# A change to a kernel

A Trainium2 kernel in Tile. Each change is traced through the code before it is run; then its result is given, and at the end why.

## The inputs

From the reference program:

~~~python
D_MODEL = 1024
BATCH = 1
SEQ = 512
DEPTH = 2
CHUNK = 64
N_MIXERS = 2
N_CONV_LAYERS = (DEPTH + 1) // 2
N_SSD_LAYERS = DEPTH // 2
N_MOD = 6
EPS = 1e-6
SC_WIDTH = 3
M_EXPAND = 2
M_D_INNER = M_EXPAND * D_MODEL
M_HEAD_DIM = 64
M_N_HEADS = M_D_INNER // M_HEAD_DIM
M_N_GROUPS = 8
M_HEADS_PER_GROUP = M_N_HEADS // M_N_GROUPS
M_D_STATE = 128
M_CONV_WIDTH = 4
M_CONV_DIM = M_D_INNER + 2 * M_N_GROUPS * M_D_STATE
M_IN_DIM = M_D_INNER + M_CONV_DIM + M_N_HEADS
SSD_CHUNK = CHUNK
D_FF = -(-8 * D_MODEL // (3 * 256)) * 256
DEPTH_2 = 1
HEAD_DIM = 64
A_HEADS = 8
A_KV_HEADS = 2
A_WINDOW = 128
B_HEADS = 8
B_KV_GROUPS = 2
CMP_BLOCK = 32
CMP_STRIDE = 16
CMP_HIDDEN = 256
SLC_BLOCK = 64
SLC_TOPK = 16
NSA_WINDOW = 512
NUM_BUCKETS = 32
MAX_DISTANCE = 128
D_FF_2 = 2816
CONV_WIDTH = 3
Q_BLOCK = 128
NEG = -1e30
BIG = 1e30
A_Q_DIM = A_HEADS * HEAD_DIM
A_KV_DIM = A_KV_HEADS * HEAD_DIM
B_Q_DIM = B_HEADS * HEAD_DIM
B_KV_DIM = B_KV_GROUPS * HEAD_DIM
def setup_inputs(seed=0):
    out = dict(first_inputs(seed))
    for name, value in second_inputs(seed + 1).items():
        if name != "x":
            out[name + "_2"] = value
    return out
def setup_inputs(seed=0):
    import zlib
    import numpy as np
    out = dict(_drawn_inputs(seed))
    spreads = {}
    factors = {'m_conv_b': 7.031,
     'm_d': 3.149,
     'm_norm_g': 8.0,
     'norm_mix_2': 8.0,
     'attn_sinks_2': 64.0,
     'cmp_pos_k_2': 8.0,
     'cmp_pos_v_2': 11.042,
     'norm_ffn_2': 4.268,
     'conv_b_2': 8.0}
    for name, (base, spread) in spreads.items():
        noise = np.random.default_rng([zlib.crc32(name.encode()), seed]).standard_normal(out[name].shape)
        drawn = base * np.exp(spread * noise) if base else spread * noise
        out[name] = __import__('jax').numpy.asarray(drawn.astype(out[name].dtype))
    for name, factor in factors.items():
        out[name] = (out[name] * factor).astype(out[name].dtype)
    return out
~~~

## The kernel

This version passes the check below. Parts that the changes do not touch are left out, as marked.

~~~python
import math
from contextlib import ExitStack
import numpy as np
import concourse.bass as bass
import concourse.tile as tile
from concourse import mybir
from concourse._compat import with_exitstack
from concourse.masks import make_identity
import concourse._compat as _compat
def _warn_once_fixed(msg, *args, **kwargs):
    pass
_compat.warn_once_per_call_stack = _warn_once_fixed
# ... lines 13 to 22 left out
OP = mybir.AluOpType
# ... lines 24 to 26 left out
T = 512
# ... lines 28 to 32 left out
class WeightStream:
# ... lines 34 to 38 left out
    def add(self, loads, shape, subs):
        self.items.append({"loads": loads, "shape": shape, "raw": None})
        for s in subs:
            self.subs.append((len(self.items) - 1, s))
    def add_in(self, w, cols, kd=KD, group=128):
        n = sum(c for _, c in cols)
        row = w.shape[-1]
        loads, o = [], 0
        for c0, c in cols:
            loads.append(((slice(None), slice(o, o + c)), dram(w, c0, [[row, 128], [128 * row, kd], [1, c]])))
            o += c
        subs = [(slice(None), slice(j, min(j + group, n))) for j in range(0, n, group)]
        self.add(loads, [kd, n], subs)
    def add_out(self, w, half, k0, nk):
        row = w.shape[-1]
        src = dram(w, k0 * 128 * row + half * 512, [[row, 128], [128 * row, nk], [1, 512]])
        subs = [(slice(j, min(j + 2, nk)), slice(None)) for j in range(0, nk, 2)]
        self.add([((slice(None), slice(None)), src)], [nk, 512], subs)
    def _load(self, upto):
        while self.loaded < min(upto + 1, len(self.items)):
            it = self.items[self.loaded]
            a, b = it["shape"]
            raw = self.pool.tile([128, 2048], F32, name="wraw", bufs=self.rb)
# ... lines 62 to 65 left out
    def _split(self, upto):
        while self.split < min(upto + 1, len(self.subs)):
# ... lines 68 to 71 left out
            h = self.pool.tile([128, 1024], F32R, name="wh", bufs=self.sb)
            l = self.pool.tile([128, 1024], F32R, name="wl", bufs=self.sb)
            h = h[:, :a * b].rearrange("p (a b) -> p a b", b=b)
            l = l[:, :a * b].rearrange("p (a b) -> p a b", b=b)
            self.nc.scalar.activation(h, raw, AF.Copy)
            self.nc.vector.tensor_tensor(l, raw, h.bitcast(F32), OP.subtract)
# ... lines 78 to 84 left out
    def get(self, ahead=None):
        k = self.used
        self.used += 1
        self._split(k + (self.sb - 1 if ahead is None else ahead))
        return self.subs[k][1]
@with_exitstack
def kernel_body(ctx: ExitStack, tc: tile.TileContext, I, out, stop=None):
    nc = tc.nc
    pe, act, dve, pool, sync = nc.tensor, nc.scalar, nc.vector, nc.gpsimd, nc.sync
    const = ctx.enter_context(tc.tile_pool(name="const", bufs=1))
    wpool = ctx.enter_context(tc.tile_pool(name="wpool", bufs=3))
    keep = ctx.enter_context(tc.tile_pool(name="keep", bufs=1))
    phase = {}
    dpool = ctx.enter_context(tc.tile_pool(name="dpool", bufs=1, space=bass.MemoryType.DRAM))
    ctx.enter_context(tc.manual_schedule())
    ws = WeightStream(nc, wpool, 2, 4)
    def ps(name="ps"):
        return phase["psum"][1].tile([128, 512], F32, name=name, bufs=phase["banks"][name])
    def open_pool(key, name, **kw):
        st = ExitStack()
        phase[key] = (st, st.enter_context(tc.tile_pool(name=name, bufs=1, **kw)))
    def open_psum(name, **banks):
        if "psum" in phase:
            close_pool("psum")
        phase["banks"] = banks
        open_pool("psum", name, space=PSUM)
    def close_pool(key):
        phase.pop(key)[0].close()
    def work(shape, name, bufs=1, dt=F32):
        return phase["work"][1].tile(shape, dt, name=name, bufs=bufs)
    def hidden():
        return phase["hid"][1].tile([128, T], F32, name="hid", bufs=phase["nhid"])
    def tmp(name="t512", bufs=None, n=512, dt=F32):
# ... lines 118 to 124 stand in the diff
    nc.gpsimd.memset(ones, 1.0)
    def plan():
        def outw(w, nk):
            for half in range(2):
                for k in range(0, nk, 4):
                    ws.add_out(w, half, k, min(4, nk - k))
        for j in range(4):
            for g in (1, 2, 0):
                ws.add_in(I["a_w_in"], [(g * D + j * 256, 256)])
# ... lines 134 to 151 left out
        for w in (I["cmp_w1_k_2"], I["cmp_w1_v_2"]):
            for k in range(0, 16, 8):
                ws.add([((slice(None), slice(None)), dram(w, k * 128 * 256, [[256, 128], [128 * 256, 8], [1, 256]]))],
# ... lines 155 to 172 left out
    def columns(src, rows, name):
        dst = const.tile([128, rows], F32, name=name)
        r0 = 0
        while r0 < rows:
            n = min(128, rows - r0)
            t = tmp(n=128, name="tcol", bufs=2)
            pool.dma_start(t[:n], dram(src, r0 * 128, [[128, n], [1, 128]]))
            p = ps()
            pe.transpose(p[:, :n], t[:n], ident[:n, :n])
# ... lines 182 to 188 left out
    p0 = ps()
    pe.transpose(p0[:, :8], t8, ident[:8, :8])
# ... lines 191 to 193 left out
    def ada_load(p, kt, bufs=1):
        t = work([128, 2048], "big", bufs)
        (sync if p == 0 else pool).dma_start(t, dram(I["ada_w"], kt * 128 * 12288 + p * 2048, [[12288, 128], [1, 2048]]))
        return t
    def ada_step(p, kt, raw):
        if kt == 0:
            ada_begin(p)
            ada_ps[p] = ps("py")
        for q in range(4):
            pe.matmul(ada_ps[p][32 * q:32 * q + 32, :], c_col[:, kt:kt + 1].to_broadcast([128, 32]),
                      raw[:, q * 512:(q + 1) * 512], start=(kt == 0), stop=(kt == 7),
                      tile_position=(0, 32 * q))
    class Ada:
        def __init__(self, pieces, bufs):
            self.todo = [(p, kt) for p in pieces for kt in range(8)]
            self.bufs, self.ready = bufs, []
            for _ in range(bufs):
# ... lines 211 to 274 left out
    def mean_square(src, n, name="ms"):
        m = col(name, 6)
        junk = keep.tile([128, D + 1], BF16, name="junk")
        act.activation(junk[:, :n], src, AF.Square, scale=1.0 / 32.0, accum_out=m)
        return m
    class Split:
        def __init__(self):
            self.h = [keep.tile([128, 4, T], F32R, name=f"xh{i}") for i in range(2)]
            self.l = [keep.tile([128, 4, T], F32R, name=f"xl{i}") for i in range(2)]
            self.first = []
# ... lines 285 to 289 left out
    def hrow(b):
        if "hrow" not in phase or b % 2 == 0:
            phase["hrow"] = work([128, 2, D], "big", phase["nbig"])
        return phase["hrow"][:, b % 2, :]
    def scale_rows(b, A):
        h = hx[b] = hrow(b)
        if len(A) == 1:
            dve.tensor_tensor(h, x[b][:, :D], A[0], OP.mult)
        else:
            for i in range(2):
                sl = slice(512 * i, 512 * i + 512)
                dve.tensor_tensor(h[:, sl], x[b][:, sl], A[i], OP.mult)
    def diagonal(r):
        d = keep.tile([128, 128], F32, name="diag", bufs=2)
        dve.tensor_scalar(d, ident, r, None, op0=OP.mult)
        return d
    def turn(b, diag, B, X, tag):
        h = hx.pop(b)
        r = []
        for i in range(2):
            p = ps(tag)
            for k in range(4):
                kt = 4 * i + k
                o = p[:, k * 128:(k + 1) * 128]
                if B is not None:
                    lhsT, rhs = B(kt)
                    pe.matmul(o, lhsT, rhs, start=True, stop=False)
                pe.matmul(o, h[:, kt * 128:(kt + 1) * 128], diag, start=(B is None), stop=True)
            p3 = p.rearrange("p (k t) -> p k t", k=4)
            act.activation(X.h[i][:, :, b * 128:(b + 1) * 128], p3, AF.Copy)
            r.append(p3)
        return r
    def low(b, r, X):
        sl = slice(b * 128, (b + 1) * 128)
        for i in range(2):
            dve.tensor_tensor(X.l[i][:, :, sl], r[i], X.h[i][:, :, sl].bitcast(F32), OP.subtract)
    def shift_rows(n):
        t = keep.tile([8, 128], F32, name="shift", bufs=2)
        pool.dma_start(t, dram(mod[0:1, 0:1], n * D, [[128, 8], [1, 128]]))
        return lambda kt: (t, ident[:8, kt:kt + 1].to_broadcast([8, 128]))
    def gemm_in(X, w, p, n=128, nk=KD, o=0):
        wh, wl = w
        for kt in range(nk):
# ... lines 333 to 335 left out
            pe.matmul(p[:n], b, X.H(kt), start=False, stop=(kt == nk - 1))
        return p
    def gemm_half(X, w, p, n, half):
        wh, wl = w
        s = slice(256 * half, 256 * half + 256)
# ... lines 341 to 345 left out
    class First:
        def __init__(self, X, ns):
            self.X, self.ns, self.w, self.p = X, ns, [], []
        def begin(self, upto):
            while len(self.w) < min(upto, len(self.ns)):
                i = len(self.w)
                self.w.append(ws.get(len(self.ns) - 1 - i))
                self.p.append(ps())
                gemm_half(self.X, self.w[i], self.p[i], self.ns[i], 0)
        def end(self):
            for i, n in enumerate(self.ns):
                gemm_half(self.X, self.w[i], self.p[i], n, 1)
                if i < len(self.ns) - 1:
                    ws.prefetch(i + 1)
            self.X.first = list(zip(self.p, self.ns))
    def gx(X, n=128):
        if X.first:
            p, m = X.first.pop(0)
            assert m == n
            return p
        return gemm_in(X, ws.get(), ps(), n=n)
# ... lines 367 to 373 stand in the diff
                    h = work([128, T], "hh", 5, F32R)
                    l = work([128, T], "hl", 5, F32R)
                    act.activation(h, hid[k], AF.Copy)
                    dve.tensor_tensor(l, hid[k], h.bitcast(F32), OP.subtract)
                    parts[k] = (h, l)
            def mm(k, b, wh, wl):
                h, l = parts[k]
                s = slice(b * 128, (b + 1) * 128)
                pe.matmul(banks[b], h[:, s], wh, start=(k == 0), stop=False)
                pe.matmul(banks[b], h[:, s], wl, start=False, stop=False)
                pe.matmul(banks[b], l[:, s], wh, start=False, stop=(k == nk - 1))
            tail = TAIL if half else 2
# ... lines 386 to 388 left out
            for k in range(nk):
                if k % 2 == 0:
                    w = ws.get(2 if half and k > nk - tail else None)
# ... lines 392 to 394 left out
                if k < nk - tail:
                    for b in range(4):
                        mm(k, b, *W[k])
            for b in range(4):
                for k in range(nk - tail, nk):
                    mm(k, b, *W[k])
                (tail_done if half else half_done)(b, banks[b])
    def sublayer_out(hid, nk, G, A, B, first=None, gain=None):
        yg, ss, t, r1, ms, dg, tp = {}, {}, {}, {}, {}, {}, {}
        X = Split() if first else None
        F = First(X, first) if first else None
        def half_done(b, bank):
            if gain is not None:
                xb = x[b][:, :512]
                dve.scalar_tensor_tensor(xb, bank, gain, xb, op0=OP.mult, op1=OP.add)
                return
            m = mean_square(bank, 512)
            ss[b] = col("ss", 4)
            pool.tensor_scalar(ss[b], m, EPS, None, op0=OP.add)
            yg[b] = work([128, 512], "yg", 4)
            dve.tensor_tensor(yg[b], bank, G[:, :512], OP.mult)
        def stats(b, bank):
            if gain is not None:
                t[b] = bank
                return
            m = mean_square(bank, 512)
            t[b] = tmp()
            dve.tensor_tensor(t[b], bank, G[:, 512:], OP.mult)
            v = col("v1", 4)
            pool.tensor_tensor(v, m, ss[b], OP.add)
            r1[b] = rsqrt(v)
        def update(b):
            lo, hi = x[b][:, :512], x[b][:, 512:D]
            if gain is None:
                dve.scalar_tensor_tensor(lo, yg[b], r1[b], lo, op0=OP.mult, op1=OP.add)
            dve.scalar_tensor_tensor(hi, t[b], gain if gain is not None else r1[b], hi, op0=OP.mult, op1=OP.add)
            ms[b] = mean_square(x[b], D + 1)
        def normed(b):
            ms[b] = rsqrt(ms[b])
            if first:
                scale_rows(b, [A])
        def tail_done(b, bank):
            if not first:
                stats(b, bank)
# ... lines 439 to 441 left out
                dve.scalar_tensor_tensor(h, x[b][:, :D], ms[b], A, op0=OP.mult, op1=OP.mult)
                sync.dma_start(dram(out, b * 128 * D, [[D, 128], [1, D]]), h)
                return
            if b > 1:
                tp[b - 2] = turn(b - 2, dg[b - 2], B, X, "ps")
# ... lines 447 to 452 left out
            stats(b, bank)
            if b:
                dg[b - 1] = diagonal(ms[b - 1])
            if b == 3:
# ... lines 457 to 459 left out
                finish_first(X, F, B, dg, tp, lambda: dg.__setitem__(3, diagonal(ms[3])))
        gemm_out(hid, nk, half_done, tail_done)
        return X
    def finish_first(X, F, B, dg, tp, last_diag):
# ... lines 464 to 477 left out
        act.activation(y, src, AF.Identity, bias=bias, scale=taps[-1])
# ... lines 479 to 498 left out
    def finish(xtiles):
        for b in range(4):
            sync.dma_start(dram(out, b * 128 * D, [[D, 128], [1, D]]), xtiles[b][:, :D])
    def swiglu(X, fill=None):
# ... lines 503 to 520 left out
    def ssd(X):
        wp = phase["work"][1]
        G, R, P = 8, 4, 64
# ... lines 524 to 540 left out
        S = [128, 4, 32]
# ... lines 542 to 589 left out
        banks = {}
# ... lines 591 to 636 left out
        def turn_b(g):
# ... lines 638 to 641 left out
            bt = d["bt"] = work([128, 384], "bt")
# ... lines 643 to 656 left out
        def part3(g):
            d = st[g]
            hs = slice(4 * g, 4 * g + 4)
# ... lines 660 to 666 left out
            for c in range(3):
# ... lines 668 to 670 left out
                else:
                    dve.tensor_tensor(S1.rearrange("p (h e) -> p h e", h=R),
                                      states[c].rearrange("p (h e) -> p h e", h=R),
                                      r3(dec)[:, c, hs, None].to_broadcast([128, R, P]), OP.mult)
                    dve.tensor_tensor(S1, S1, pp[c], OP.add)
                states.append(S1)
        def part4(g, j):
            d = st[g]
            p = ps("py")
            for e in range(2):
                h = 2 * j + e
                for c in range(4):
# ... lines 683 to 685 left out
                    if c:
                        pe.matmul(o, d["S"][c][:, 64 * h:64 * h + 64], d["ce"][:, h, cut(c - 1)], start=False, stop=True,
                                  tile_position=(0, 64 * e))
            y = tmp()
            f = 2 * g + j
            dve.scalar_tensor_tensor(y, d[f"x{j}"], dcol[:, f:f + 1], p, op0=OP.mult, op1=OP.add)
            z = d[f"z{j}"]
            dve.tensor_tensor(z, y, z, OP.mult)
            sq = d[f"sq{j}"] = work([128, T], "mm", 2)
            act.activation(sq, z, AF.Square, scale=1.0 / 16.0)
        def part5(g):
            d = st[g]
            p = ps()
# ... lines 699 to 701 left out
            v = col("v4", 2, 4)
            dve.tensor_scalar(v, p[:, :4], EPS, None, op0=OP.add)
            d["r"] = rsqrt(v, 4)
        def part6(g):
            d = st.pop(g)
            p = ps()
            for c in range(4):
                pe.matmul(p[:, cut(c)], d["r"][:, c:c + 1].to_broadcast([128, 128]), ident, start=True, stop=True)
            for j in range(2):
                h = hidden()
                f = 2 * g + j
                dve.scalar_tensor_tensor(h, d[f"z{j}"], mnorm[:, f:f + 1], p, op0=OP.mult, op1=OP.mult)
                hid.append(h)
# ... lines 715 to 755 left out
                part1(g)
        return hid
    def bias_tables():
        oh = work([33, 2048], "onehot")
        pool.dma_start(oh, I["t5_onehot"])
        tab = work([33, 16], "tab")
        last = work([32, 8], "last")
        pool.memset(tab, -1e30)
# ... lines 764 to 779 stand in the diff
                pe.matmul(p[:, 8 * (s - s0):8 * (s - s0) + 8], oh[:, o:o + 128], tab[:, 8:], start=True, stop=True)
            act.activation(cmp_bias[:, :, s0:s0 + n].rearrange("p h s -> p s h"),
                           p[:, :8 * n].rearrange("p (s h) -> p s h", h=8), AF.Copy)
    def attention(X):
        att = phase["att"][1]
        yA = att.tile([128, 4, T], F32, name="yA")
        yB = att.tile([128, 4, T], F32, name="yB")
        def near_bias(k):
            t = work([128, 8, 256], "bias")
            pool.dma_start(t, dram(bias_rep[0:1, 0:1, 0:1], 127 + 8 * k * 384, [[16 * 384 - 1, 128], [384, 8], [1, 256]]))
            return t
# ... lines 791 to 796 stand in the diff
        w2k = work([128, 2, 128], "w2k")
        w2v = work([128, 2, 64], "w2v")
        for e in range(2):
            pool.dma_start(w2k[:, :, 64 * e:64 * e + 64], dram(I["cmp_w2_k_2"], 0, [[64, 128], [64 * 128, 2], [1, 64]]))
        pool.dma_start(w2v, dram(I["cmp_w2_v_2"], 0, [[64, 128], [64 * 128, 2], [1, 64]]))
        val = {}
        def halves(e):
            return slice(64 * e, 64 * e + 64), slice(64 - 64 * e, 128 - 64 * e)
        def q_stack(p):
            r = []
            for e in range(2):
                t = work([128, T], "qs", 8, F32R)
                a, b = halves(e)
                act.activation(t[a], p[a], AF.Copy, scale=0.125)
                dve.scalar_tensor_tensor(t[b], p[a], 0.125, t[a].bitcast(F32), op0=OP.mult, op1=OP.subtract)
                r.append(t)
            return r
        def k_stack(p, n):
            r = []
            for e in range(2):
                h = work([128, T], f"kh{n}", 2, F32R)
                l = work([128, T], f"kl{n}", 2, F32R)
                a, b = halves(e)
                act.activation(h[a], p[a], AF.Copy)
                act.activation(h[b], p[a], AF.Copy)
                dve.tensor_tensor(l[a], p[a], h[a].bitcast(F32), OP.subtract)
                dve.tensor_tensor(l[b], p[a], h[a].bitcast(F32), OP.subtract)
                r.append((h, l))
            return r
        def v_copy(p):
            t = tmp()
            act.activation(t, p, AF.Copy)
            return t
        def v_stack(t, n):
            q = ps()
            for c in range(4):
                pe.transpose(q[:, 128 * c:128 * c + 128], t[:, 128 * c:128 * c + 128], ident)
            v = work([128, 2, 4, 128], f"v{n}", 1, F32R)
            q4 = q.rearrange("p (c g e) -> p g c e", c=4, g=2)
            for g in range(2):
                act.activation(v[:, g, :, :64], q4[:, g], AF.Copy)
                dve.tensor_tensor(v[:, g, :, 64:], q4[:, g], v[:, g, :, :64].bitcast(F32), OP.subtract)
            return v
        def gemm_steps(out, n=128):
            w = ws.get()
            p = ps("pf")
            wh, wl = w
            for kt in range(KD):
                a, b = wh[:, kt, :n], wl[:, kt, :n]
                pe.matmul(p[:n], a, X.H(kt), start=(kt == 0), stop=False)
                pe.matmul(p[:n], a, X.L(kt), start=False, stop=False)
                pe.matmul(p[:n], b, X.H(kt), start=False, stop=(kt == KD - 1))
                yield
            out.append(p)
        def compress_steps(z, pos, key):
            parts = {}
            def prepare(s):
# ... lines 854 to 857 left out
                for g in range(2):
                    a = z[g][:, 8 * s:8 * s + 8]
                    a = bass.AP(tensor=a.tensor, offset=a.offset, ap=[list(a.ap[0]), [2, 4], [16, 31]])
                    dve.tensor_tensor(blk[:, :, g, :31], a, pos[:, 4 * s:4 * s + 4, None].to_broadcast([128, 4, 31]), OP.add)
                b2 = blk.rearrange("p m g c -> p m (g c)")
                act.activation(bh, b2, AF.Copy)
                dve.tensor_tensor(bl, b2, bh.bitcast(F32), OP.subtract)
                parts[s] = bh, bl
            prepare(0)
            yield
            p = ps("pf")
            for s in range(4):
                if s < 3:
                    prepare(s + 1)
                wh, wl = ws.get()
                bh, bl = parts[s]
                for j in range(4):
# ... lines 875 to 878 left out
                    if j % 2:
                        yield
            h = work([128, 256], "blk")[:64]
            act.activation(h, p[:64, :256], AF.Gelu_apprx_tanh)
            yield "next"
            p = ps()
            for j in range(2):
                pe.transpose(p[:, 64 * j:64 * j + 64], h[:, 128 * j:128 * j + 128], ident[:64, :64])
            hT = work([128, 128], "hT")
            act.activation(hT, p[:, :128], AF.Copy)
            yield "next"
            p = ps()
            if key == "kc":
# ... lines 892 to 896 left out
                act.activation(kh, pk, AF.Copy)
                dve.tensor_tensor(kl, pk, kh.bitcast(F32), OP.subtract)
                val[key] = kh, kl
            else:
                vc = work([32, 2, 128], "vc", 1, F32R)
                for g in range(2):
                    for j in range(2):
                        pe.matmul(p[:32, 64 * g:64 * g + 64], hT[:, 64 * j + 32 * g:64 * j + 32 * g + 32], w2v[:, j, :],
                                  start=(j == 0), stop=(j == 1))
                pv = p[:32, :128].rearrange("p (g e) -> p g e", g=2)
                act.activation(vc[:, :, :64], pv, AF.Copy)
                dve.tensor_tensor(vc[:, :, 64:], pv, vc[:, :, :64].bitcast(F32), OP.subtract)
                val[key] = vc
# ... lines 910 to 915 stand in the diff
                z = val["z" + key] = []
                for g in range(2):
                    t = att.tile([128, T], F32, name="ga", bufs=4)
                    a = halves(g)[0]
                    act.activation(t[:64], p[a], AF.Copy)
                    dve.tensor_copy(t[64:, :T - 1], p[a, 1:])
# ... lines 922 to 965 stand in the diff
                r = next(fill, "end")
                if r in ("unit", "end"):
                    return
                n -= 1
        def drain(key):
            while key not in val:
                assert next(fill) != "unit"
        class Unit:
# ... lines 974 to 1054 stand in the diff
                d = self.d = work([128, 4, 128], "wdiag", 2)
                dve.tensor_tensor(d, ident[:, None, :].to_broadcast([128, 4, 128]), z[:, :, None].to_broadcast([128, 4, 128]),
                                  OP.mult)
            def turn(self, c):
# ... lines 1059 to 1093 stand in the diff
            val["qA"] += q_stack(gx(X))
        val["kA"] = k_stack(gx(X), 0)
# ... lines 1096 to 1117 stand in the diff
            self.l = work([128, 4, T], name + "l", 1, F32R)
            act.activation(self.h, y, AF.Copy)
            dve.tensor_tensor(self.l, y, self.h.bitcast(F32), OP.subtract)
        def H(self, kt):
            return self.h[:, kt, :]
        def L(self, kt):
            return self.l[:, kt, :]
    def merge(X, yA, yB, ga):
        YA, YB = Split4(yA, "ya"), Split4(yB, "yb")
        hid = []
        for half in range(2):
            gb = []
            if half:
                ga = ga + []
                for i in range(4):
                    t = work([128, T], "ga2", 4)
                    act.activation(t, gx(X), AF.Sigmoid)
                    ga.append(t)
            for i in range(4):
                t = work([128, T], "gb", 5)
                act.activation(t, gx(X), AF.Sigmoid)
                gb.append(t)
            ua = []
            for i in range(2):
                w = ws.get()
                for o in range(2):
                    a = ga[4 * half + 2 * i + o]
                    if half == 0:
                        act.activation(a, a, AF.Sigmoid)
                    p = gemm_in(YA, w, ps(), nk=4, o=128 * o)
                    dve.tensor_tensor(a, a, p, OP.mult)
                    ua.append(a)
            for i in range(2):
                w = ws.get()
                for o in range(2):
                    k = 2 * i + o
                    p = gemm_in(YB, w, ps(), nk=4, o=128 * o)
                    h = hidden()
                    dve.tensor_tensor(gb[k], gb[k], p, OP.mult)
                    dve.tensor_tensor(h, gb[k], ua[k], OP.add)
                    hid.append(h)
        return hid
    phase["nbig"] = 8
# ... lines 1161 to 1175 left out
    for kt in range(8):
        ada_step(0, kt, raws[kt])
        cols.append(next(params)())
# ... lines 1179 to 1181 left out
    for q in (2, 3):
        p = ps()
        pe.matmul(p, ones[32 * q:32 * q + 1, :], o[32 * q:32 * q + 1, :], start=True, stop=True)
        A.append(p)
    def B(kt):
        q = kt // 4
        return o[32 * q:32 * q + 1, 128 * (kt % 4):128 * (kt % 4) + 128], ones[32 * q:32 * q + 1, :]
    X = Split()
# ... lines 1190 to 1193 left out
    for b in range(4):
        if b < 2:
            tp[b] = turn(b, dg[b], B, X, "py")
# ... lines 1197 to 1199 left out
    finish_first(X, F, B, dg, tp, lambda: None)
# ... lines 1201 to 1205 left out
    phase.update(nhid=8, nbig=2)
# ... lines 1207 to 1210 left out
    def fill_a(k):
        for _ in range(4 * (k + 1) // 3 - 4 * k // 3):
            ada.step()
    for j in range(0, 8, 2):
        k = 3 * (j // 2)
        cs = []
        for _ in range(2):
            p = gx(X)
            t = tmp()
            act.activation(t, p, AF.Copy)
            cs.append(t)
        fill_a(k)
        ys = []
        for i in range(2):
            p = gx(X)
            u = tmp()
            dve.tensor_tensor(u, cs[i], p, OP.mult)
            f = j + i
            ys.append(conv(u, [aconv[:, 8 * k + f:8 * k + f + 1] for k in range(3)], 0.0))
        fill_a(k + 1)
        for i in range(2):
            p = gx(X)
            h = hidden()
            dve.tensor_tensor(h, ys[i], p, OP.mult)
            hid.append(h)
        fill_a(k + 2)
    X = sublayer_out(hid, 8, row("rowG", 2), row("rowA", 4), shift_rows(3), [128] * 4)
    if stop == "s0":
        close_pool("work")
        close_pool("hid")
        finish(x)
# ... lines 1242 to 1245 left out
    phase.update(nhid=KF, nbig=1)
# ... lines 1247 to 1250 left out
    X = sublayer_out(hid, KF, row("rowG", 5), row("rowA", 7), shift_rows(6), [32, 128, 128, 128])
    close_pool("work")
    close_pool("hid")
    if stop == "s1":
        finish(x)
        close_pool("x")
        return close_pool("psum")
    phase["nhid"] = 16
    phase["nbig"] = 1
    open_pool("hid", "h1")
    open_pool("work", "w2")
    phase["ntmp"] = 3
    hid = ssd(X)
    close_pool("work")
    phase["ntmp"] = 4
    open_pool("work", "w3")
    X = sublayer_out(hid, 16, row("rowG", 8), row("rowA", 10), shift_rows(9), [128] * 4)
    close_pool("work")
    close_pool("hid")
    if stop == "s2":
        finish(x)
        close_pool("x")
        return close_pool("psum")
    phase["nhid"] = KF
    open_pool("hid", "h2")
    open_pool("work", "w4")
    hid = swiglu(X)
    X = sublayer_out(hid, KF, row("rowG", 11), bcast("rowA", I["norm_mix_2"], 0), None, [128] * 4)
    close_pool("work")
    close_pool("hid")
    if stop == "s3":
        finish(x)
        close_pool("x")
        return close_pool("psum")
# ... lines 1285 to 1291 stand in the diff
    open_x("x1", saved)
    phase["ntmp"] = 4
    open_pool("hid", "h3", side="right")
    open_pool("work", "w8")
    hid = merge(X, *att)
    close_pool("work")
    close_pool("att")
    open_pool("work", "w6")
    X = sublayer_out(hid, 8, None, bcast("rowA", I["norm_ffn_2"], 0), None, [128] * 4, gain=1.0)
    close_pool("work")
    close_pool("hid")
    if stop == "s4":
        finish(x)
        close_pool("x")
        return close_pool("psum")
    phase["nhid"] = KF
# ... lines 1308 to 1337 left out
def kernel(**inputs):
# ... lines 1339 to 1341 left out
    from concourse import mybir as _mybir
    from concourse.bass_utils import run_bass_kernel_spmd as _run
    nc = _bacc.Bacc("TRN2", target_bir_lowering=False, num_devices=1)
    arrays, args = {}, {}
    for name in _INS + list(_CONSTS):
        a = _np.ascontiguousarray(_CONSTS[name] if name in _CONSTS else inputs[name])
        arrays[f"in_{name}_dram"] = a
        args[name] = nc.dram_tensor(f"in_{name}_dram", a.shape, _mybir.dt.from_np(a.dtype), kind="ExternalInput").ap()
    outs = [nc.dram_tensor(f"out_{i}_dram", s, _mybir.dt.from_np(_np.dtype(d)), kind="ExternalOutput").ap()
            for i, (s, d) in enumerate(_OUTS)]
# ... lines 1352 to 1355 left out
~~~

## The check

Each version is built for the chip and then run in the instruction-level simulator with its race detector on. The run must end, and the outputs must be finite and agree with the reference within bounds. A version can fail by a data race, a semaphore race, a deadlock, NaN or inf, wrong values, a read of memory that it has not written, or a refusal by the build. The simulator fills memory that was never written with NaN and refuses most reads of bytes that still belong to an earlier tile. Tile gives a tile its slot at its first write; tiles of one tag take their slots in the order in which the code first writes them, while other ready work may be reordered; a deadlock over slots is found when the kernel is built.

## Change 1, to the kernel above

~~~diff
--- before.py
+++ after.py
@@ -118,7 +118,7 @@
         return work([128, n], name, bufs or phase.get("ntmp", 4), dt)
     def col(name="c1", bufs=8, n=1):
         return keep.tile([128, n], F32, name=name, bufs=bufs)
-    open_psum("psum0", ps=5, py=2, pf=1)
+    open_psum("psum0", ps=4, py=2, pf=2)
     ident = const.tile([128, 128], F32, name="ident")
     make_identity(nc, ident)
     ones = const.tile([128, 128], F32, name="ones")
@@ -367,7 +367,7 @@
     TAIL = 4
     def gemm_out(hid, nk, half_done, tail_done):
         for half in range(2):
-            banks = [ps(t) for t in (("py", "py", "pf", "ps") if half else ("ps",) * 4)]
+            banks = [ps(t) for t in (("py", "py", "pf", "pf") if half else ("ps",) * 4)]
             parts = {}
             def split(k):
                 if k < nk:
@@ -764,16 +764,15 @@
         pool.dma_start(tab[:32], I["rel_bias_table_2"])
         pool.dma_start(last, dram(I["rel_bias_table_2"], 31 * 16 + 8, [[0, 32], [1, 8]]))
         dve.tensor_tensor(tab[:32, 8:], tab[:32, 8:], last, OP.subtract)
-        rows = work([16, 384], "brows")
         for k in range(2):
-            p = ps()
+            p = ps("pf")
             pe.matmul(p[:8, :384], tab[:, 8 * k:8 * k + 8], oh[:, 1024 + 512 * k:1024 + 512 * k + 384], start=True, stop=True)
             r = work([8, 384], "brow8", 2)
             act.activation(r, p[:8, :384], AF.Copy)
             pool.dma_start(bias_row[8 * k:8 * k + 8, :], r)
         pool.dma_start(bias_rep, dram(bias_row[0:1, 0:1], 0, [[0, 128], [384, 16], [1, 384]]))
         for s0 in range(0, 55, 28):
-            p = ps()
+            p = ps("pf")
             n = min(28, 55 - s0)
             for s in range(s0, s0 + n):
                 o = 512 - 16 * (s - 24) - 31
@@ -791,6 +790,10 @@
         bias = {"a": near_bias(0)}
         sink = work([128, 8], "sink")
         pool.dma_start(sink, dram(I["attn_sinks_2"], 0, [[0, 128], [1, 8]]))
+        nsink = work([128, 8], "nsink")
+        dve.tensor_scalar(nsink, sink, -1.0, None, op0=OP.mult)
+        zero = work([128, 1], "zero")
+        pool.memset(zero, 0.0)
         late = work([128, 1], "late")
         pool.memset(late, 1.0)
         pool.affine_select(late, late, pattern=[[0, 1]], compare_op=OP.is_ge, fill=0.0, base=-31, channel_multiplier=1)
@@ -910,6 +913,9 @@
         ga = []
         def fillers():
             b = []
+            def wait(key, n):
+                while done[key] < n:
+                    yield "unit"
             for key in ("kc", "vc"):
                 yield from gemm_steps(b)
                 p = b.pop()
@@ -922,44 +928,42 @@
                     z.append(t)
             yield from compress_steps(val["zkc"], pos_k, "kc")
             yield from compress_steps(val["zvc"], pos_v, "vc")
-            while now[0] < 3:
-                yield "unit"
-            val["qB"] = []
-            for _ in range(2):
+            for h in range(2):
+                yield from wait("S", 4 + 4 * h)
+                r = []
+                for _ in range(2):
+                    yield from gemm_steps(b)
+                    r += q_stack(b.pop())
+                val[f"qB{h}"] = r
+                if h:
+                    break
                 yield from gemm_steps(b)
-                val["qB"] += q_stack(b.pop())
-            yield from gemm_steps(b)
-            val["ks"] = k_stack(b.pop(), 1)
-            yield from gemm_steps(b)
-            t = v_copy(b.pop())
-            yield from gemm_steps(b, 24)
-            val["vs"] = v_stack(t, 1)
-            t = att.tile([128, T], F32, name="ga", bufs=4)
-            act.activation(t[:24], b.pop()[:24], AF.Sigmoid)
-            yield "next"
-            p = ps()
-            for c in range(4):
-                pe.transpose(p[:, 24 * c:24 * c + 24], t[:24, 128 * c:128 * c + 128], ident[:24, :24])
-            gates = val["gates"] = work([128, 4, 3, 8], "gates")
-            dve.tensor_copy(gates, p[:, :96].rearrange("p (c h b) -> p c b h", c=4, h=8))
-            while now[0] < 7:
-                yield "unit"
-            for _ in range(2):
+                val["ks"] = k_stack(b.pop(), 1)
                 yield from gemm_steps(b)
-                val["qB"] += q_stack(b.pop())
-            val["B"] = True
+                t = v_copy(b.pop())
+                yield from gemm_steps(b, 24)
+                val["vs"] = v_stack(t, 1)
+                t = att.tile([128, T], F32, name="ga", bufs=4)
+                act.activation(t[:24], b.pop()[:24], AF.Sigmoid)
+                yield "next"
+                p = ps()
+                for c in range(4):
+                    pe.transpose(p[:, 24 * c:24 * c + 24], t[:24, 128 * c:128 * c + 128], ident[:24, :24])
+                gates = work([128, 4, 3, 8], "gates")
+                dve.tensor_copy(gates, p[:, :96].rearrange("p (c h b) -> p c b h", c=4, h=8))
+                val["gates"] = gates
             yield from gemm_steps(b)
             val["kw"] = k_stack(b.pop(), 0)
             yield from gemm_steps(b)
             t = v_copy(b.pop())
-            yield "next"
+            yield from wait("V", 14)
             val["vw"] = v_stack(t, 0)
             for _ in range(4):
                 yield from gemm_steps(b)
                 t = att.tile([128, T], F32, name="ga", bufs=4)
                 act.activation(t, b.pop(), AF.Copy)
                 ga.append(t)
-        now = [0]
+        done = {"S": 0, "V": 0}
         fill = fillers()
         def pump(n):
             while n > 0:
@@ -974,81 +978,88 @@
             def __init__(self, kind, g, qb):
                 self.kind, self.g, self.qb = kind, g, qb
                 self.nk = {"a": 256 if qb else 128, "c": 32}.get(kind, 128 * (qb + 1))
+                self.nb = max(1, self.nk // 128)
+                self.per = min(4, 512 // self.nk)
                 self.hs = slice(4 * g, 4 * g + 4)
-            def start(self):
+                self.P = [None] * 4
+                self.t = {}
+                self.banks = 4 // self.per
+            def scores(self, i):
                 g, qb, nk, kind = self.g, self.qb, self.nk, self.kind
-                if kind != "a":
-                    drain("B")
+                if kind == "a":
+                    q = val["qA"]
+                else:
+                    drain(f"qB{g}")
+                    q = val[f"qB{g}"]
                     if "b" not in bias:
                         bias["b"] = near_bias(1)
-                if kind == "w":
-                    drain("vw")
-                q = [t[:, 128 * qb:128 * qb + 128] for t in val["qA" if kind == "a" else "qB"][4 * g:4 * g + 4]]
-                m = self.m = col("m4", 3, 4)
+                q = [t[:, 128 * qb:128 * qb + 128] for t in (q[4 * g:4 * g + 4] if kind == "a" else q)]
+                p = ps()
+                if i == 0:
+                    n = self.n = col("m4", 4, 4)
+                    self.mf = col("mf", 2, 4) if nk > 256 else None
+                n = self.n
                 if kind == "c":
-                    p = ps()
+                    drain("kc")
                     k = val["kc"]
                     for r in range(4):
-                        for i in range(2):
-                            pe.matmul(p[:, 32 * r:32 * r + 32], q[r], k[i][:, g, :], start=(i == 0), stop=(i == 1))
-                    P = self.P = work([128, 4, 32], "Pc", 2)
+                        for j in range(2):
+                            pe.matmul(p[:, 32 * r:32 * r + 32], q[r], k[j][:, g, :], start=(j == 0), stop=(j == 1))
+                    P = work([128, 4, 32], "Pc", 2)
+                    self.P = P
                     s0 = 24 - 8 * qb
                     pool.memset(P[:, :, 31:], -1e30)
                     dve.tensor_tensor(P[:, :, :31], p[:, :128].rearrange("p (r c) -> p r c", r=4)[:, :, :31],
                                       cmp_bias[:, self.hs, s0:s0 + 31], OP.add)
-                    dve.tensor_reduce(m, P, axis=mybir.AxisListType.X, op=OP.max)
-                    dve.tensor_tensor(P, P, m[:, :, None].to_broadcast([128, 4, 32]), OP.subtract)
+                    dve.tensor_reduce(n, P, axis=mybir.AxisListType.X, op=OP.max)
+                    dve.tensor_tensor(P, P, n[:, :, None].to_broadcast([128, 4, 32]), OP.subtract)
                     return
-                ks = val[{"a": "kA", "s": "ks", "w": "kw"}[kind]][g]
+                key = {"a": "kA", "s": "ks", "w": "kw"}[kind]
+                drain(key)
+                ks = val[key][g]
                 bt = bias["a" if kind == "a" else "b"]
-                P = self.P = work([128, 4, T], "P", 2)
                 near = min(nk, 256)
-                far = self.far = nk - near
-                mf = col("mf", 2, 4) if far else None
+                far = nk - near
                 k0 = (qb + 1) * 128 - nk
-                self.s = []
-                per = 512 // nk if nk <= 256 else 1
+                for r in range(self.per * i, self.per * i + self.per):
+                    o = p[:, (r % self.per) * nk:(r % self.per) * nk + nk]
+                    for j in range(2):
+                        pe.matmul(o, q[r], ks[j][:, k0:k0 + nk], start=(j == 0), stop=(j == 1))
+                Pi = work([128, T], "P", 9)
+                for r in range(self.per * i, self.per * i + self.per):
+                    P = self.P[r] = Pi[:, (r % self.per) * nk:(r % self.per) * nk + nk]
+                    o = p[:, (r % self.per) * nk:(r % self.per) * nk + nk]
+                    dve.tensor_tensor_reduce(P[:, far:nk], o[:, far:], bt[:, 4 * g + r, 256 - near:], scale=-1.0,
+                                             scalar=3e38, op0=OP.add, op1=OP.min, accum_out=n[:, r:r + 1])
+                    if far:
+                        dve.tensor_tensor_reduce(P[:, :far], o[:, :far], zero.to_broadcast([128, far]), scale=-1.0,
+                                                 scalar=3e38, op0=OP.add, op1=OP.min, accum_out=self.mf[:, r:r + 1])
+            def exps(self):
+                kind, n, nk = self.kind, self.n, self.nk
+                z = self.z = col("z4", 4, 4)
+                if kind == "c":
+                    act.activation(self.P, self.P, AF.Exp)
+                    return
+                if self.mf is not None:
+                    dve.tensor_tensor(n, n, self.mf, OP.min)
+                if kind == "a":
+                    dve.tensor_tensor(n, n, nsink[:, self.hs], OP.min)
                 for r in range(4):
-                    if r % per == 0:
-                        bank = ps()
-                    p = bank[:, (r % per) * nk:(r % per) * nk + nk]
-                    self.s.append(p)
-                    for i in range(2):
-                        pe.matmul(p, q[r], ks[i][:, k0:k0 + nk], start=(i == 0), stop=(i == 1))
-                for r in range(4):
-                    dve.tensor_tensor_reduce(P[:, r, far:nk], self.s[r][:, far:], bt[:, 4 * g + r, 256 - near:], scale=1.0,
-                                             scalar=-3e38, op0=OP.add, op1=OP.max, accum_out=m[:, r:r + 1])
-                    if far:
-                        dve.tensor_reduce(mf[:, r:r + 1], self.s[r][:, :far], axis=mybir.AxisListType.X, op=OP.max)
-                if far:
-                    dve.tensor_tensor(m, m, mf, OP.max)
+                    act.activation(self.P[r], self.P[r], AF.Exp, bias=n[:, r:r + 1], scale=-1.0,
+                                   accum_out=z[:, r:r + 1])
                 if kind == "a":
-                    dve.tensor_tensor(m, m, sink[:, self.hs], OP.max)
-                n = self.n = col("n4", 3, 4)
-                dve.tensor_scalar(n, m, -1.0, None, op0=OP.mult)
-            def middle(self):
-                P, m, kind, nk = self.P, self.m, self.kind, self.nk
-                z = col("z4", 3, 4)
+                    e = self.e = col("e4", 2, 4)
+                    dve.tensor_tensor(e, n, nsink[:, self.hs], OP.subtract)
+                    act.activation(e, e, AF.Exp)
+            def weights(self):
+                z, kind = self.z, self.kind
                 if kind == "c":
-                    act.activation(P, P, AF.Exp)
-                    dve.tensor_reduce(z, P, axis=mybir.AxisListType.X, op=OP.add)
-                else:
-                    n, far = self.n, self.far
-                    zf = col("zf", 2, 4) if far else None
-                    if kind == "a":
-                        dve.tensor_tensor(m, sink[:, self.hs], n, OP.add)
-                        act.activation(m, m, AF.Exp)
-                    for r in range(4):
-                        act.activation(P[:, r, far:nk], P[:, r, far:nk], AF.Exp, bias=n[:, r:r + 1], accum_out=z[:, r:r + 1])
-                        if far:
-                            act.activation(P[:, r, :far], self.s[r][:, :far], AF.Exp, bias=n[:, r:r + 1],
-                                           accum_out=zf[:, r:r + 1])
-                    if far:
-                        dve.tensor_tensor(z, z, zf, OP.add)
-                    if kind == "a":
-                        dve.tensor_tensor(z, z, m, OP.add)
+                    dve.tensor_reduce(z, self.P, axis=mybir.AxisListType.X, op=OP.add)
+                if kind == "a":
+                    dve.tensor_tensor(z, z, self.e, OP.add)
                 dve.reciprocal(z, z)
                 if kind != "a":
+                    drain("gates")
                     dve.tensor_tensor(z, z, val["gates"][:, self.qb, "csw".index(kind), self.hs], OP.mult)
                 if kind == "c" and self.qb == 0:
                     dve.tensor_scalar(z, z, late, None, op0=OP.mult)
@@ -1059,35 +1070,35 @@
                 n = min(128, self.nk)
                 p = ps()
                 for r in range(4):
-                    pe.matmul(p[:n, 128 * r:128 * r + 128], self.P[:, r, n * c:n * c + n], self.d[:, r, :],
-                              start=True, stop=True)
+                    P = self.P[:, r, :] if self.kind == "c" else self.P[r]
+                    pe.matmul(p[:n, 128 * r:128 * r + 128], P[:, n * c:n * c + n], self.d[:, r, :], start=True, stop=True)
                 h = work([128, T], "pth", 2, F32R)
                 l = work([128, T], "ptl", 2, F32R)
                 act.activation(h[:n], p[:n], AF.Copy)
                 dve.tensor_tensor(l[:n], p[:n], h[:n].bitcast(F32), OP.subtract)
-                return h[:n], l[:n]
-            def finish(self, between):
-                kind, g, qb = self.kind, self.g, self.qb
-                nb = max(1, self.nk // 128)
-                if kind in "ac":
+                self.t[c] = h[:n], l[:n]
+            def values(self, c):
+                kind, g, qb, nb = self.kind, self.g, self.qb, self.nb
+                key = {"a": "vA", "c": "vc", "s": "vs", "w": "vw"}[kind]
+                drain(key)
+                if kind in "ac" and c == 0:
                     Y[0] = ps("py")
                 kb0 = qb + 1 - nb if kind == "a" else 0
-                t = self.turn(0)
-                between()
-                for c in range(nb):
-                    nxt = self.turn(c + 1) if c + 1 < nb else None
-                    v = val["vc"][:, g, :] if kind == "c" else val[{"a": "vA", "s": "vs", "w": "vw"}[kind]][:, g, kb0 + c, :]
-                    pe.matmul(Y[0], v, t[0], start=(kind in "ac" and c == 0), stop=False)
-                    pe.matmul(Y[0], v, t[1], start=False, stop=(kind in "aw" and c == nb - 1))
-                    t = nxt
-                if kind in "aw":
-                    y = yA if kind == "a" else yB
-                    t = tmp()
-                    act.activation(t[:64], Y[0][64:], AF.Copy)
-                    for e in range(2):
-                        dve.tensor_tensor(y[64 * e:64 * e + 64, 2 * g:2 * g + 2, 128 * qb:128 * qb + 128],
-                                          Y[0][:64].rearrange("p (f e t) -> p f e t", f=2, e=2)[:, :, e],
-                                          t[:64].rearrange("p (f e t) -> p f e t", f=2, e=2)[:, :, e], OP.add)
+                v = val[key][:, g, :] if kind == "c" else val[key][:, g, kb0 + c, :]
+                h, l = self.t.pop(c)
+                pe.matmul(Y[0], v, h, start=(kind in "ac" and c == 0), stop=False)
+                pe.matmul(Y[0], v, l, start=False, stop=(kind in "aw" and c == nb - 1))
+                if kind in "aw" and c == nb - 1:
+                    return self.collect, Y[0]
+            def collect(self, Yb):
+                g, qb = self.g, self.qb
+                y = yA if self.kind == "a" else yB
+                t = tmp()
+                act.activation(t[:64], Yb[64:], AF.Copy)
+                for e in range(2):
+                    dve.tensor_tensor(y[64 * e:64 * e + 64, 2 * g:2 * g + 2, 128 * qb:128 * qb + 128],
+                                      Yb[:64].rearrange("p (f e t) -> p f e t", f=2, e=2)[:, :, e],
+                                      t[:64].rearrange("p (f e t) -> p f e t", f=2, e=2)[:, :, e], OP.add)
         Y = [None]
         val["qA"] = []
         for _ in range(4):
@@ -1096,22 +1107,49 @@
         t = v_copy(gx(X))
         units = [Unit("a", g, qb) for g in range(2) for qb in range(4)]
         units += [Unit(k, g, qb) for g in range(2) for qb in range(4) for k in "csw"]
-        units[0].start()
-        val["vA"] = v_stack(t, 0)
-        units[0].middle()
-        pump(2)
-        for i, u in enumerate(units):
-            now[0] = i + 1
-            nxt = units[i + 1] if i + 1 < len(units) else None
-            if nxt:
-                nxt.start()
-            u.finish(nxt.middle if nxt else lambda: None)
-            pump(pace(u, i))
+        pieces = [(u, c) for u in units for c in range(u.nb)]
+        due, tasks, first = {}, {}, 0
+        for u in units:
+            due[first - 3] = due.get(first - 3, []) + [u]
+            first += u.nb
+        slot = None
+        for d in sorted(due, reverse=True):
+            for u in reversed(due[d]):
+                for i in reversed(range(u.banks)):
+                    slot = d if slot is None or d < slot else slot
+                    while len(tasks.get(slot, [])) >= PER_SLOT and slot > -3:
+                        slot -= 1
+                    tasks.setdefault(slot, []).insert(0, (u, i))
+        later = None
+        for i in range(-3, len(pieces)):
+            if i + 1 in range(len(pieces)):
+                pieces[i + 1][0].turn(pieces[i + 1][1])
+            if later:
+                later[0](later[1])
+                later = None
+            n = pace(i)
+            pump(n // 2)
+            for u, k in tasks.get(i, []):
+                u.scores(k)
+                if k == u.banks - 1:
+                    done["S"] += 1
+            if i == -3:
+                val["vA"] = v_stack(t, 0)
+            pump(n - n // 2)
+            if i >= 0:
+                later = pieces[i][0].values(pieces[i][1])
+                done["V"] += 1
+            for u in due.get(i - 1, []):
+                u.weights()
+            for u in due.get(i, []):
+                u.exps()
+        later[0](later[1])
         while next(fill, "end") != "end":
             pass
         return yA, yB, ga
-    def pace(u, i):
-        return 11 if u.kind == "a" else 2
+    PER_SLOT = 2
+    def pace(i):
+        return 6 if i < 14 else 2
     class Split4:
         def __init__(self, y, name):
             self.h = work([128, 4, T], name + "h", 1, F32R)
@@ -1285,7 +1323,7 @@
     save_x()
     phase["nhid"] = 8
     open_pool("att", "att")
-    phase["ntmp"] = 3
+    phase["ntmp"] = 2
     open_pool("work", "w5")
     att = attention(X)
     close_pool("work")
~~~

### Trace

1. Hunks in order.
   - `open_psum`: tag ps 5→4, pf 1→2, py 2; still 8 banks.
   - `gemm_out`, second half: the last bank moves from ps to pf.
   - `bias_tables`: two `ps()` become `ps("pf")`; the unused `rows` goes.
   - `attention`: new `nsink` [128,8] and `zero` [128,1].
   - Fillers: `wait(key, n)` on `done`; `qB` becomes `qB0`/`qB1`.
   - `Unit`: `start/middle/finish` become `scores/exps/weights/turn/values/collect`. P goes from 2×[128,4,512] to 9×[128,512]. Logits are negated, with min in place of max. Tags m4 3→4, z4 3→4, n4 and zf removed, e4 2 added.
   - Main loop: software pipeline over pieces, with `PER_SLOT = 2`.
   - `ntmp` 3→2 for w5.

2. PSUM counts. In `gemm_out`, ps previously held one output bank plus four others; now it holds only the four others, and pf carries two output banks. `First` takes four `ps()` banks, which exactly fills the tag. Does anything ask for ps while `X.first` holds all four? `bias_tables` would be such a place if it is called there; it now uses pf. In `attention`, the four `q_stack(gx(X))` calls pop and read all four before `k_stack(gx(X), 0)` writes a fifth. The bodies of `finish_first`, `swiglu` and much of `ssd` are left out, as are the lines around the opening `A.append(p)`, so their peak use of ps cannot be counted.

3. Filler order against the weight stream. Old: 2 q, ks, v, the 24-column gate gemm, 2 q, kw, v, 4 ga. New, h=0: 2 q, ks, v, gate; h=1: 2 q, then `break`; then kw, v, 4 ga. The `ws.get()` order is the same. `qB0` has four stacks for g=0 and `qB1` four for g=1, and non-a units use `q` unsliced, so the head indices agree.

4. Pieces. For kind a, nb is 1,2,2,2 per g, so 14 pieces (0..13). Then g=0: c14 s15 w16, c17 s18-19 w20-21, c22 s23-25 w26-28, c29 s30-33 w34-37. For g=1: c38 s39 w40, c41 s42-43 w44-45, c46 s47-49 w50-52, c53 s54-57 w58-61. `due` is first−3. At iteration i: turn(i+1), the delayed collect, scores, values(i), weights for due i−1, exps for due i. A unit with first piece f gets exps at f−3, weights at f−2 and its first turn at f−1. For f=0 these are −3, −2, −1, inside the loop that starts at −3. Each value is written before its read.

5. Task slots, filled backwards at two per slot. w58: 54, 55. s54: 50, 51. c53: 49. w50: 46, 47. s47: 43, 44. c46: 42. w34: 30, 31. s30: 26, 27. c29: 25. w26: 22, 23. s23: 19, 20. c22: 18. w20: 17. s18: 15. c17: 14. w16: 13. s15: 12. c14: 11. Kind a: u7 9, u6 7, u5 5, u4 4, u3 2, u2 0, u1 −2, u0 −3. `slot` only decreases and `insert(0, ...)` keeps unit order, so banks are scored in order and never after their due.

6. Do nine P slots suffice? s23 holds 4 from 20 until turn(25) at iteration 24. w26 adds 2 at 22 and 2 at 23, total 8. At 26, w26's 4 plus 2 of s30 give 6; at 27 turn(28) precedes scores, so w26's 4 are free. s30 lives until 32 and w34 arrives at 30 and 31: 8. s47 until 48 with w50 at 46 and 47: 8. s54 until 56 with w58 at 54 and 55: 8. The peak is 8 of 9, so no slot cycle.

7. Other tags. `wdiag` (2): the next d is written at iteration f+nb−2, after the turn that last reads the old one. `pth/ptl` (2): t[i+1] is made while t[i] waits, and t[i−1] is consumed. Pc (2): c14 is written at 11 and last read at 13; c17 is written at 14. mf, m4: a unit's value lives from its first score to its exps. e4 (2): exps at d, read at d+1. z4 (4): at most two live. py (2): the collect at the start of iteration i reads the old bank before values(i) opens the next one.

8. Is a reused operand tile overwritten early? qs has 8 slots, all taken by qA. `wait("S", 4)` lets qB0 in only after units 0..3 are scored, so qA[0:4] has no reader left; `wait("S", 8)` does the same for qA[4:8]. kw reuses kh0 after S≥8, when kA is finished. vw reuses v0 (one slot) after `wait("V", 14)`, which is exactly the 14 a-pieces. The `bias` tag has one slot: `near_bias(1)` comes at iteration 11, after the last a score at 9.

9. Can `assert next(fill) != "unit"` fire? kc and vc precede every wait. qB0 is drained at 11 and gates at 12, with S≥8. kw at 13 crosses the S≥8 wait, which is satisfied. vw at 16 needs V≥14, and V is 16. None fires, and the closing `while next(fill, "end")` loop finds all waits met.

10. `ntmp = 2`. The first `v_copy` lives until `v_stack` at i=−3. The vs copy starts only after S≥4 and ends at its stack. The vw copy may wait for V≥14 while collects take the other slot, one at a time. Two slots cover this. `ga` (4): zkc and zvc fill it, and compression ends before the gate tile.

11. Arithmetic. With the scale applied to the sum before the reduction, P = −(s+b) and n = min P = −max. exp(−P+n) is exp(logit−max). Masked entries are +1e30 in P, below the 3e38 start value, and their exp is 0. `mf` takes the far columns through `zero`. The sink gives n = min(n, −sink) and e = exp(n+sink), as before. The exp now covers all of P[:nk], both parts written by `scores`, so z needs no zf. How `scale` enters the accumulated value is builder behaviour; the Trainium skill does not say.

12. Operands. The reduce reads one PSUM input (o) and one SBUF input, within the Trainium skill's PSUM page limit of one PSUM tensor input for VectorE. `zero` and `nsink` are written once by memset and `tensor_scalar` before any score. Score groups sharing a bank each run start to stop before the next opens, so the bit clearing that page describes harms no open sum.

13. Space in w5: P 18432−16384 = +2048, t512 −2048, nsink 32 and zero 4 before padding. The keep pool loses one small column slot net. The growth is tens of bytes.

14. Weighing. Nothing printed fails. The riskiest new access is P with nine slots, closed by the peak of 8; the reuse of v0 is closed by `yield from wait("V", 14)`. Remaining doubt, in order: ps at four banks inside left-out code (deadlock), then the meaning of `scale=-1.0`. The forecast is a pass.

Verdict before the run: it passes the check (chance of passing: 79 in 100).

### Result

The version passed the check.

## Why change 1 passed

A near version deadlocked:

~~~text
DeadlockException: Deadlock detected!
Tile ps_608 (needed by I-609, InstMatmult from kernel.py::769) is waiting for a slot of tag 'ps' (without tag= or offset=, a tile's tag is its name) of pool 'psum0' (bufs=4); all of that tag's slots are held by ps_343, ps_368, ps_415, ps_440.
If the tiles on a line above must be live at the same time, raise bufs= for their tag or give some of them another tag.
  line 1389, in kernel: with _tile.TileContext(nc) as tc:
~~~

From that version to this one:

~~~diff
--- before.py
+++ after.py
@@ -766,5 +766,5 @@
         dve.tensor_tensor(tab[:32, 8:], tab[:32, 8:], last, OP.subtract)
         for k in range(2):
-            p = ps()
+            p = ps("pf")
             pe.matmul(p[:8, :384], tab[:, 8 * k:8 * k + 8], oh[:, 1024 + 512 * k:1024 + 512 * k + 384], start=True, stop=True)
             r = work([8, 384], "brow8", 2)
@@ -773,5 +773,5 @@
         pool.dma_start(bias_rep, dram(bias_row[0:1, 0:1], 0, [[0, 128], [384, 16], [1, 384]]))
         for s0 in range(0, 55, 28):
-            p = ps()
+            p = ps("pf")
             n = min(28, 55 - s0)
             for s in range(s0, s0 + n):
@@ -1026,6 +1026,7 @@
                     for j in range(2):
                         pe.matmul(o, q[r], ks[j][:, k0:k0 + nk], start=(j == 0), stop=(j == 1))
+                Pi = work([128, T], "P", 9)
                 for r in range(self.per * i, self.per * i + self.per):
-                    P = self.P[r] = work([128, T], "P", 9)
+                    P = self.P[r] = Pi[:, (r % self.per) * nk:(r % self.per) * nk + nk]
                     o = p[:, (r % self.per) * nk:(r % self.per) * nk + nk]
                     dve.tensor_tensor_reduce(P[:, far:nk], o[:, far:], bt[:, 4 * g + r, 256 - near:], scale=-1.0,
@@ -1045,5 +1046,5 @@
                     dve.tensor_tensor(n, n, nsink[:, self.hs], OP.min)
                 for r in range(4):
-                    act.activation(self.P[r][:, :nk], self.P[r][:, :nk], AF.Exp, bias=n[:, r:r + 1], scale=-1.0,
+                    act.activation(self.P[r], self.P[r], AF.Exp, bias=n[:, r:r + 1], scale=-1.0,
                                    accum_out=z[:, r:r + 1])
                 if kind == "a":
~~~

The easiest place to break was the ps tag, cut to four banks by `open_psum("psum0", ps=4, py=2, pf=2)`. `First.begin` takes one bank per sub-tile with `self.p.append(ps())`. With `[128] * 4` that is all four, and they stay held in `X.first` until `gx` pops them and their readers finish.

The near version still wrote `p = ps()` in `bias_tables`. Its message has `ps_608` wait for a slot while `ps_343`, `ps_368`, `ps_415` and `ps_440` hold all four; the waiting matmul is `pe.matmul(p[:8, :384], ...)`. The holders are likely the `First` banks, since the message does not name their lines. They cannot be released until `gx` pops them and their readers finish. The rule, that a tile waits for a free slot of its tag, comes from the message.

Both requests in `bias_tables` are now `ps("pf")`, a tag with two banks that `First` does not use. The kernel before the change had `ps=5`, which left a fifth bank for these requests.

The P edit, one `Pi` per bank instead of one tile per head, does not explain the message. Counted by hand, either form peaks at 8 of 9 slots (the per-head form alone was not run). The new order keeps that peak.

On a chip. No chip run of this version is shown, and a pass in the simulator leaves that open.

The trace in hindsight. The forecast was right. Step 2 decided it: it found that four `First` banks fill ps and named `bias_tables` as the caller that would block, "it now uses pf". It left the call's position conditional, and the near version's message makes that position likely. Step 14 nevertheless ranked P as riskiest.

The recount gives P a peak of 8 of 9, and V is 16 when vw is drained. Step 13 leaves out the removed `brows`, 384 × 4 = 1536 bytes per partition; its pool is not printed, so the sum there stays incomplete.

The pass settles the two doubts of step 14 for the simulator: ps use in left-out code, and the meaning of `scale=-1.0`, which was a guess.

To carry over. When a PSUM tag loses a bank, list the tiles held across phases, here the four in `X.first`, and check that every request made before their readers run uses another tag or still has a free slot.
